# A change to a kernel

A Trainium2 kernel in raw Bass. Each change is traced through the code before it is run; then its result is given, and at the end why.

## The inputs

From the reference program:

~~~python
D_MODEL = 2048
BATCH = 1
SEQ = 256
DEPTH = 1
PLE_DIM = 256
MIX_WIDTH = D_MODEL
LRU_WIDTH = MIX_WIDTH // 2
LRU_BLOCKS = 16
LRU_BLOCK_DIM = LRU_WIDTH // LRU_BLOCKS
CONV_WIDTH = 4
LRU_C = 8.0
HEAD_DIM = 64
N_HEADS = (MIX_WIDTH - LRU_WIDTH) // HEAD_DIM
N_KV = 4
HEADS_PER_KV = N_HEADS // N_KV
KV_W = N_KV * HEAD_DIM
CMP_LEN = 32
CMP_STRIDE = 16
CMP_HIDDEN = 256
SEL_BLOCK = 64
N_SELECT = 16
N_LOCAL_FORCED = 2
WINDOW = 512
Q_BLOCK = 128
SEL_Q_CHUNK = 32
N_BUCKETS = 32
MAX_DISTANCE = 128
D_FF = 4 * D_MODEL
NORM_EPS = 1e-6
NEG_INF = -1e30
FORCE_SCORE = 1e4
IN_SIZES = (LRU_WIDTH, LRU_WIDTH, N_HEADS * HEAD_DIM, KV_W, KV_W, KV_W, KV_W, KV_W, KV_W, 3 * N_HEADS)
IN_DIM = sum(IN_SIZES)
SPLIT_POINTS = tuple(int(v) for v in np.cumsum(IN_SIZES)[:-1])
DEPTH_2 = 2
N_EVEN = (DEPTH_2 + 1) // 2
N_ODD = DEPTH_2 // 2
SB_HEADS = 8
SB_HEAD_DIM = 128
SB_WIDTH = SB_HEADS * SB_HEAD_DIM
SB_BLOCK = 128
GLA_HEADS = 8
GLA_DK = 64
GLA_DV = 128
GLA_GATE_RANK = 16
def setup_inputs(seed=0):
    out = dict(first_inputs(seed))
    for name, value in second_inputs(seed + 1).items():
        if name != "x":
            out[name + "_2"] = value
    return out
def setup_inputs(seed=0):
    import zlib
    import numpy as np
    out = dict(_drawn_inputs(seed))
    spreads = {}
    factors = {'lru_ba': 8.0,
     'lru_bx': 8.0,
     'cmp_pe_k': 4.219,
     'b_gate_2': 2.683,
     'gla_norm_gain_2': 8.0,
     's5_lambda_re_2': 8.0,
     's5_b_re_2': 2.994,
     's5_b_im_2': 3.067,
     's5_c_re_2': 2.982,
     's5_c_im_2': 3.005}
    for name, (base, spread) in spreads.items():
        noise = np.random.default_rng([zlib.crc32(name.encode()), seed]).standard_normal(out[name].shape)
        drawn = base * np.exp(spread * noise) if base else spread * noise
        out[name] = __import__('jax').numpy.asarray(drawn.astype(out[name].dtype))
    for name, factor in factors.items():
        out[name] = (out[name] * factor).astype(out[name].dtype)
    return out
~~~

## The kernel

This version passes the check below. Parts that the changes do not touch are left out, as marked.

~~~python
import numpy as np
import math
from contextlib import ExitStack
import concourse.bass as bass
from concourse import mybir
F32 = mybir.dt.float32
FR = mybir.dt.float32r
ALU = mybir.AluOpType
ACT = mybir.ActivationFunctionType
AX = mybir.AxisListType
P = 128
T = 256
D = 2048
DT = D // P
HALF = 8
EPS = 1e-6
KB = 1024
LT = 8
NH, NG, HD = 16, 4, 64
# ... lines 20 to 42 left out
    at, table = 0, {}
# ... lines 44 to 56 left out
def build(nc, plan, x_t, stream, columns, p_t, lru_w, onehot, rel_bias, toeplitz, sb_mask, gla_masks,
          gate_up, s5_b, s5_c, out):
    PH, NPAIRS = phases(plan)
    sems = {}
    ctx = ExitStack()
    def sem(name):
        if name not in sems:
            sems[name] = ctx.enter_context(nc.semaphore(name))
        return sems[name]
    BASE = 16640
    def at(name, kib, shape, dtype=F32):
        return nc.alloc_sbuf_tensor_at(name, shape, dtype, offset=BASE + int(kib * KB))
    res = at("res", 0, [P, DT, T])
    act = at("act", 16, [P, DT, 2 * T], FR)
    w_raw = at("w_raw", 48, [P, 4, HALF * P])
    w_hi = at("w_hi", 64, [P, 4, HALF * P], FR)
    w_lo = at("w_lo", 80, [P, 4, HALF * P], FR)
    low = at("low", 96, [P, 2, T])
    ev = at("ev", 98, [P, 2, T])
    fv = at("fv", 100, [P, 2, T])
    sg = at("sg", 102, [P, 2, T])
    rms = at("rms", 104, [P, T])
    ssum = at("ssum", 105, [P, T])
    rstd = at("rstd", 106, [P, T])
    cols = at("cols", 107, [P, NCOL])
# ... lines 82 to 87 stand in the diff
    neg_upper = at("neg_upper", 112.25, [P, P])
    A = 112.75
    z = at("z", A, [P, 50, T])
    lru_x = at("lru_x", A + 38, [P, LT, T])
# ... lines 92 to 110 left out
    lru_n = at("lru_n", A + 78, [P, LT, T])
    pt_cmp = at("pt_cmp", A + 46, [NCMP, 2, 2, T])
    stat = at("stat", A + 50, [P, 256])
    bias = at("bias", 16, [P, NH, 384])
# ... lines 115 to 122 stand in the diff
    zs = at("zs", A + 62, [P, 2, 2, 384])
    se = at("se", A + 68, [P, 2, 2, 384])
    sp = at("sp", A + 74, [P, 2, 384])
    sw = at("sw", A + 77, [P, 2, 384])
# ... lines 127 to 165 left out
    def col(name, n=None):
        a, b = COL[name]
        return cols[:, a:b] if n is None else cols[:, a + n:a + n + 1]
    def gain2(layer, which):
        return lambda k: col("norms2", 64 * layer + 16 * which + k)
    bank = [ctx.enter_context(nc.psum_tensor(f"bank{w}", [P, 512], F32)) for w in range(2)]
# ... lines 172 to 188 left out
    NORM = {n: k for k, n in enumerate(order)}
    acts = [n for n in ["in1", "out1", "mlp", "gate", "in2", "out2", "ffn0", "glu", "ffn1"]
            if n in ("mlp", "ffn0", "ffn1") and n in plan
            or n in ("in1", "out1") and "mix1" in plan or n == "gate" and "ple" in plan
            or n in ("in2", "out2") and "mix2" in plan or n == "glu" and "s5" in plan]
    ACTS = {n: k for k, n in enumerate(acts)}
    adds = [n for n in ["post1", "post_mlp", "gate", "post2", "post_ffn0", "post_s5", "post_ffn1"]
            if n in NORM or n == "gate" and "ple" in plan]
    ADDS = {n: DT * (k + 1) for k, n in enumerate(adds)}
    before = {"in1": 0, "mlp": ADDS.get("post1", 0), "gate": ADDS.get("post_mlp", 0),
              "in2": ADDS.get("gate", 0), "ffn0": ADDS.get("post2", 0), "s5": ADDS.get("post_ffn0", 0),
# ... lines 200 to 206 stand in the diff
    SQUARED, n_ = {}, 0
    for name_ in order:
        if not name_.startswith("post"):
            SQUARED[name_] = n_
            n_ += 8 if name_ in ("lru", "nsa") else DT
    YSQ = {name_: k * (2 * (DT - 1) + 1) for k, name_ in enumerate(POSTS)}
    GROUPS, f_no, y_no = [], 0, 0
    for s, sizes, tag in (("mlp", (16,) * FF1_GROUPS, "1_"), ("ffn0", FF2_GROUPS, "2_0_"),
# ... lines 215 to 220 left out
    F_UP2 = min(f0 for (s, g, n, up, down, f0, y0) in GROUPS if s != "mlp")
    half_loaded = [sem(f"half_loaded{q}") for q in range(4)]
    hi_ready, lo_ready = sem("hi_ready"), sem("lo_ready")
    halves_used, low_copied, drained = sem("halves_used"), sem("low_copied"), sem("drained")
    act_hi, act_ready = sem("act_hi"), sem("act_ready")
    squared, y_squares, sum_spread = sem("squared"), sem("y_squares"), sem("sum_spread")
    root_taken, rstd_ready, scaled = sem("root_taken"), sem("rstd_ready"), sem("scaled")
    res_added = sem("res_added")
# ... lines 229 to 235 stand in the diff
    PRIME = 2
    NCONST = 16 * (5 if "mix1" in plan else 2)
    def x_piece(k):
        return sem(f"x_loaded{k // 4}"), 16
    def stream_ready(name):
        return lambda k: (res_added, before[name] - DT + k + 1) if before[name] else x_piece(k)
    def split_pair(i, step, evacuate, last=False):
# ... lines 243 to 250 left out
    def run_phase(eng, name, step, evacuate, unroll=False, behind=None, alone=False, skip=0, tail=None):
        a, b = PH[name]
        a += skip
        end = b == NPAIRS
        if behind:
            looped = LT if a == 0 else 0
            if looped:
                split_pair(0, step, evacuate)
                with eng.Fori(1, looped) as i:
                    split_pair(i, step, evacuate)
            def with_more(i, w):
                (tail if tail and i == b - 1 else evacuate)(i, w)
                behind(2 * (i - a) + w)
            for i in range(a + looped, b):
                split_pair(i, step, with_more, alone and i == b - 1)
            return
        if unroll:
            for i in range(a, b):
                split_pair(i, step, evacuate, i == NPAIRS - 1)
            return
        if a == 0:
            split_pair(0, step, evacuate)
            a = 1
        with eng.Fori(a, b - 1 if end or tail else b) as i:
            split_pair(i, step, evacuate)
        if end or tail:
            split_pair(b - 1, step, tail or evacuate, end)
# ... lines 278 to 287 left out
    def _(sp_eng):
# ... lines 289 to 292 left out
        g0 = PH["glu"][0]
# ... lines 294 to 311 left out
    def _(s):
# ... lines 313 to 321 left out
        def hi(i, q):
            s.wait_ge(half_loaded[q], 16 * (i + 1))
            if not (isinstance(i, int) and i == 0):
                s.wait_ge(halves_used, 4 * i + (q - 3))
            a(w_hi[:, q, :], w_raw[:, q, :], ACT.Copy).then_inc(hi_ready, 1)
        def copy_low(i, w, n=T, src=bank):
            s.wait_ge(halves_used, 4 * i + (2 * w + 2))
            a(low[:, w, 0:n], src[w][:, n:2 * n], ACT.Copy).then_inc(low_copied, 1)
# ... lines 330 to 332 left out
        def norm(name, src, kt, sq_t, width, ready):
            n = NORM[name]
            for k in range(kt if ready else 0):
                s.wait_ge(*ready(k))
                a(sq_t[:, k, :], src[:, k, :], ACT.Square).then_inc(squared, 1)
            s.wait_ge(sum_spread, n + 1)
            a(rms[:, :], m[5][:, 0:T], ACT.Sqrt, bias=eps_col[:, :], scale=1.0 / width).then_inc(root_taken, 1)
        def root(name):
            s.wait_ge(sum_spread, NORM[name] + 1)
            a(rms[:, :], m[5][:, 0:T], ACT.Sqrt, bias=eps_col[:, :], scale=1.0 / D).then_inc(root_taken, 1)
        def root_table():
            a(no_use[:, :], eps_col[:, :], ACT.Sqrt)
# ... lines 345 to 356 left out
        def act_high(name, src, ready):
            for k in range(DT):
                s.wait_ge(*ready(k))
                a(act[:, k, 0:T], src[:, k, :], ACT.Copy).then_inc(act_hi, 1)
        def scaled_ready(name, first=0):
            return lambda k: (scaled, SCALED[name] + k + 1)
# ... lines 363 to 366 left out
        if "mix1" in plan:
# ... lines 368 to 409 left out
            for lo_c, hi_c, off in ((128, 384, 127), (0, 128, 255)):
                src = bass.AP(toeplitz.tensor, off, [[383, P], [384 * P, NH], [1, hi_c - lo_c]])
# ... lines 412 to 462 left out
            for k in range(8):
                s.wait_ge(scaled, SCALED["lru"] + k + 1)
                a(act[:, k, 0:T], lru_n[:, k, :], ACT.Copy).then_inc(act_hi, 1)
            norm("nsa", z[:, 8:16, :], 8, z[:, 24:32, :], LT * P, lambda k: (sem("o_cp"), 8))
            for k in range(8):
                s.wait_ge(scaled, SCALED["nsa"] + k + 1)
                a(act[:, 8 + k, 0:T], z[:, 24 + k, :], ACT.Copy).then_inc(act_hi, 1)
            run_phase(s, "out1", hi, copy_low, tail=low_tail)
        def up1_low(i, w, src=bank):
            copy_low(i, w, src=src)
            s.wait_ge(f_val, 2 * (i - cur[1]) + (w + cur[2] + 1))
            a(fv[:, w, :], fv[:, w, :], ACT.Square).then_inc(sem("f_square"), 1)
            s.wait_ge(sem("f_square"), 2 * (i - cur[1]) + (w + cur[2] + 1))
            a(ffn[:, 2 * (i - cur[1]) + w, 0:T], fv[:, w, :], ACT.Copy).then_inc(f_hi, 1)
        def up2_low(i, w, src=bank):
            copy_low(i, w, src=src)
            if w == 0:
                s.wait_ge(sem("gate_scaled"), (i - cur[1]) + (cur[2] - F_UP2 + 1))
                a(sg[:, 0, :], ev[:, 0, :], ACT.Silu).then_inc(gate_ready, 1)
            else:
                s.wait_ge(f_val, (i - cur[1]) + (cur[2] + 1))
                a(ffn[:, i - cur[1], 0:T], fv[:, 0, :], ACT.Copy).then_inc(f_hi, 1)
        def feed_forward(layer, name, up_low, post, gain):
# ... lines 486 to 491 stand in the diff
                        for w in range(2):
                            up_low(PH[up][0], w, m)
                    run_phase(s, up, hi, up_low, behind=s5_behind if five else None, skip=1 if g == 0 else 0)
                    if g == LAST_GROUP[layer]:
                        root_table()
                    run_phase(s, down, hi, copy_low, behind=s5_behind_down if five else None, alone=five,
                              tail=low_tail if g == LAST_GROUP[layer] else None)
                    if five:
                        s.wait_ge(lo_ready, 4 * PH["glu"][0])
                        s.dma_start(c_raw[:, :, :, :], s5_c).then_inc(sem("c_loaded"), 16)
        cur = [0, 0, 0]
        def s5_behind(u):
            if u == 0:
                if "ffn0" in plan:
                    s.wait_ge(halves_used, 4 * PH["up2_0_2"][0])
                s.dma_start(b_raw[:, :, :, :], s5_b).then_inc(sem("s5_loaded"), 16)
                a(s5t[:, 0, :], col("log_step"), ACT.Exp).then_inc(sem("s5_par"), 1)
# ... lines 509 to 517 left out
        def b_turned(n, dst):
            s.wait_ge(sem("blhs_mm"), n + 1)
            a(dst[:, (n // 4) % 2, 4 * (n % 4):4 * (n % 4) + 4, :], m[n % 4][:, :].rearrange("p (k c) -> p k c", k=4),
              ACT.Copy).then_inc(sem("blhs_cp"), 1)
        def s5_behind_down(u):
            n = u - 8
            if 0 <= n < 8:
# ... lines 525 to 560 stand in the diff
                s.wait_ge(sem("sbv_mm"), n + 1)
                a(sb_v[:, n // 2, 512 * (n % 2):512 * (n % 2) + 512], m[n][:, :], ACT.Copy).then_inc(sem("sbv_cp"), 1)
            def sb_exp(n):
                s.wait_ge(sem("sb_z"), n + 1)
# ... lines 565 to 574 left out
            for n in range(SBH // 2):
# ... lines 576 to 581 left out
                for j in range(2):
                    s.wait_ge(sem("sb_o"), 2 * n + j + 1)
                    a(z[:, 2 * n + j, :], m[4 + j][:, 0:T], ACT.Copy).then_inc(sem("sb_cp"), 1)
# ... lines 585 to 622 left out
        if "s5" in plan:
            norm("s5", res, DT, u5_sq, D, stream_ready("s5"))
            g0 = PH["glu"][0]
# ... lines 626 to 645 left out
            def gelu(b, n):
# ... lines 647 to 649 left out
                for i in range(4):
                    for even in range(2):
                        q0 = 64 * (i % 2) + 32 * even
                        src = (five_a, five_c)[b][2 * n + i // 2][q0:q0 + 32, 0:(k1 - k0) * width].rearrange("p (k c) -> p k c", c=width)
                        if even:
                            first, end, src = 128 * b, 128 * b + 128, src[:, :, 0:64]
                        else:
                            first, end, src = (127, 256, src) if b else (1, 126, src[:, :, 1:64])
# ... lines 658 to 697 left out
    GATES, n_ = {}, 0
    for name_ in PH:
        GATES[name_] = n_
# ... lines 701 to 705 left out
    def _(v):
# ... lines 707 to 712 left out
        def lo(i, q):
            v.wait_ge(hi_ready, 4 * i + (q + 1))
            e.tensor_tensor(w_lo[:, q, :], w_raw[:, q, :], w_hi[:, q, :].bitcast(F32), ALU.subtract).then_inc(lo_ready, 1)
        def drain(i, w, dst, n=T, src=bank):
            v.wait_ge(low_copied, 2 * i + (w + 1))
# ... lines 718 to 724 stand in the diff
            v.wait_ge(rstd_ready, n + 1)
            def scale(k):
                e.scalar_tensor_tensor(y[:, k, :], y[:, k, :], gain(k), rstd[:, :], ALU.mult, ALU.mult).then_inc(y_scaled, 1)
            scale(0)
            for k in range(DT):
                if k + 1 < DT:
                    scale(k + 1)
                v.wait_ge(y_scaled, base + k + 1)
# ... lines 733 to 738 stand in the diff
        def enter_stage(post, post_gain, pre, gain):
            first = PH[FIRST[pre]][0]
            lo(first, 3)
            def low_part(k):
                v.wait_ge(act_hi, DT * ACTS[pre] + k + 1)
                e.scalar_tensor_tensor(act[:, k, T:2 * T], res[:, k, :], gain(k), act[:, k, 0:T].bitcast(F32),
                                       ALU.mult, ALU.subtract).then_inc(act_ready, 1)
# ... lines 746 to 748 left out
            v.wait_ge(root_taken, NORM[pre] + 1)
            e.reciprocal(rms[:, :], rms[:, :]).then_inc(rstd_ready, 1)
            lo(first + 1, 2)
            v.wait_ge(rstd_ready, NORM[pre] + 1)
        def norm(name, src, kt, gain, dst):
            n = NORM[name]
            v.wait_ge(root_taken, n + 1)
            e.reciprocal(rstd[:, :], rms[:, :]).then_inc(rstd_ready, 1)
            v.wait_ge(rstd_ready, n + 1)
            for k in range(kt):
                e.scalar_tensor_tensor(dst[:, k, :], src[:, k, :], gain(k), rstd[:, :],
                                       ALU.mult, ALU.mult).then_inc(scaled, 1)
# ... lines 761 to 765 left out
        def store(name, dst, first=0):
            def evacuate(i, w):
                drain(i, w, dst[:, 2 * (i - PH[name][0]) + w, :])
            return evacuate
        def drain_last(i, dst, add=None):
# ... lines 771 to 912 left out
        def up1(i, w, src=bank):
            drain(i, w, ev[:, w, :], src=src)
            v.wait_ge(drained, 2 * i + (w + 1))
            v.wait_ge(f_ready, 2 * (i - cur[1]) + (w + cur[2] + 1))
            e.scalar_tensor_tensor(fv[:, w, :], ev[:, w, :], 0.0, rms[:, :], ALU.max, ALU.mult).then_inc(f_val, 1)
        def up2(i, w, src=bank):
            drain(i, w, ev[:, w, :], src=src)
            v.wait_ge(drained, 2 * i + (w + 1))
            e.tensor_tensor(ev[:, w, :], ev[:, w, :], rms[:, :], ALU.mult).then_inc(sem(("gate_scaled", "up_scaled")[w]), 1)
            if w == 1:
                v.wait_ge(sem("up_scaled"), (i - cur[1]) + (cur[2] - F_UP2 + 1))
                v.wait_ge(gate_ready, (i - cur[1]) + (cur[4] + 1))
                v.wait_ge(f_ready, (i - cur[1]) + (cur[2] + PRIME))
                e.tensor_tensor(fv[:, 0, :], sg[:, 0, :], ev[:, 1, :], ALU.mult).then_inc(f_val, 1)
        def down_more(i, w):
            v.wait_ge(y_acc, 2 * (i - cur[1]) + (w + cur[3] + 1))
            drain(i, w, ev[:, w, :])
        cur = [0, 0, 0, 0, 0]
        def down_tail(i, w):
# ... lines 932 to 934 left out
            v.wait_ge(y_acc, cur[3] + PRIME)
            drain_last(i, y[:, DT - 1, :], y[:, DT - 1, :])
            square_last()
        cur = [0, 0, 0, 0, 0]
        def feed_forward(layer, name, up_fn, post, post_gain, gain):
            enter_stage(post, post_gain, name, gain)
# ... lines 941 to 946 stand in the diff
                        for w in range(2):
                            up_fn(PH[up][0], w, m)
                    run_phase(v, up, lo, up_fn, behind=s5_behind if five else None, skip=1 if g == 0 else 0)
                    cur[1] = PH[down][0]
                    run_phase(v, down, lo, down_more if g else store(down, y), behind=s5_behind_down if five else None,
                              alone=five, tail=down_tail if g == LAST_GROUP[layer] else None)
        def s5_behind(u):
# ... lines 954 to 957 left out
            if u == 0:
                v.wait_ge(sem("s5_par"), 1)
                e.tensor_tensor(t5(1), t5(0), col("lam_re"), ALU.mult).then_inc(sem("s5_ang"), 1)
# ... lines 961 to 1017 left out
        def bands(q, stage):
            r = q % 2
            dst, c_re, c_im = ((bl_dia, 13, 14), (b_dia, 16, 18))[q // 2]
            for h_ in range(2):
# ... lines 1022 to 1031 left out
                else:
                    v.wait_ge(sem("b_first"), 2 * q + h_ + 1)
                    v.wait_ge(sem("b_second"), 2 * q + h_ + 1)
                    e.tensor_tensor(band, band, b_tmp[pr, :, :], ALU.add if r else ALU.subtract).then_inc(sem("b_done"), 1)
            if stage == 2:
# ... lines 1037 to 1065 stand in the diff
                    v.wait_ge(sem("sb_ex"), 2 * n - 2)
                for j in range(2):
                    v.wait_ge(sem("sb_s"), 2 * n + j + 1)
                    e.scalar_tensor_tensor(zs[:, b, j, :], m[j][:, 0:384], 128 ** -0.5, mask_sb[:, :], ALU.mult, ALU.add).then_inc(sem("sb_zs"), 1)
# ... lines 1070 to 1073 left out
            for k in range(4):
                e.tensor_scalar(gl[:, k, :], bank[k // 2][:, T * (k % 2):T * (k % 2) + T], col("b_gate", k), None, ALU.add).then_inc(sem("gla_gl"), 1)
# ... lines 1076 to 1138 left out
        if "s5" in plan:
# ... lines 1140 to 1207 left out
            def glu(i, w):
                drain(i, w, ev[:, w, :])
                if w == 1:
                    v.wait_ge(drained, 2 * i + 2)
                    v.wait_ge(gate_ready, (i - PH["glu"][0]) + (GATES["glu"] + 1))
                    e.tensor_tensor(y[:, i - PH["glu"][0], :], sg[:, 0, :], ev[:, 1, :], ALU.mult).then_inc(sem("glu_y"), 1)
            def glu_tail(i, w):
                if w == 0:
                    glu(i, w)
                else:
                    drain_last(i, ev[:, 1, :])
                    v.wait_ge(gate_ready, GATES["glu"] + DT)
                    e.tensor_tensor(y[:, DT - 1, :], sg[:, 0, :], ev[:, 1, :], ALU.mult).then_inc(sem("glu_y"), 1)
# ... lines 1221 to 1227 left out
    def _(g):
        e = nc.gpsimd
        e.memset(ones[:, :], 1.0).then_inc(setup, 1)
        e.memset(neg_ones[:, :], -1.0).then_inc(setup, 1)
        e.memset(eps_col[:, :], EPS).then_inc(setup, 1)
        e.memset(ident[:, :], 0.0).then_inc(sem("ident0"), 1)
        g.wait_ge(sem("ident0"), 1)
        e.affine_select(out=ident[:, :], in_=ident[:, :], compare_op=ALU.not_equal, fill=1.0, base=0,
# ... lines 1236 to 1242 stand in the diff
                e.tensor_tensor(act[:, k, T:2 * T], src(k), act[:, k, 0:T].bitcast(F32), ALU.subtract).then_inc(act_ready, 1)
        def s5_zero():
            g.wait_ge(act_ready, DT * (ACTS["ffn0"] + 1))
            e.memset(bl_dia[:, :, :, :], 0.0).then_inc(sem("b_zero"), 1)
        def square_sum(name, begin, ready):
            g.wait_ge(sum_spread, NORM[name])
            e.memset(ssum[:, :], 0.0).then_inc(y_squares, 1)
            for k in range(DT - 1):
# ... lines 1251 to 1253 left out
                e.tensor_tensor(sq[:, k, :], y[:, k, :], y[:, k, :], ALU.mult).then_inc(y_squares, 1)
                g.wait_ge(y_squares, YSQ[name] + 2 * k + 2)
                e.tensor_tensor(ssum[:, :], ssum[:, :], sq[:, k, :], ALU.add).then_inc(y_squares, 1)
        for k in range(0, DT, 4):
            g.wait_ge(*x_piece(k))
        if "mix1" in plan:
# ... lines 1260 to 1263 left out
            square_sum("post1", lambda i, w: None, lambda i, w: (drained, 2 * i + (2 * PH["out1"][0] + w + 1)))
        def feed_forward(layer, name, paired):
            for (s_, gr, n, up, down, f0, y0) in GROUPS:
                if s_ != layer:
                    continue
                def f_low(tile, w):
                    g.wait_ge(f_hi, f0 + 1 + tile)
                    e.tensor_tensor(ffn[:, tile, T:2 * T], fv[:, w, :], ffn[:, tile, 0:T].bitcast(F32), ALU.subtract).then_inc(f_ready, 1)
# ... lines 1272 to 1280 left out
                def accumulate(i, w):
                    g.wait_ge(drained, 2 * i + (2 * PH[down][0] + w + 1))
                    e.tensor_tensor(y[:, 2 * i + w, :], y[:, 2 * i + w, :], ev[:, w, :], ALU.add).then_inc(y_acc, 1)
                if name == "ffn0" and gr == 2:
                    g.wait_ge(halves_used, 4 * PH[down][0])
                    e.memset(b_dia[:, :, :, :], 0.0).then_inc(sem("b_zero"), 1)
                if gr == LAST_GROUP[layer]:
                    square_sum("post_" + name, accumulate, lambda i, w: (y_acc, 2 * i + (PRIME + y0 + w + 1)))
                elif gr:
                    with g.Fori(0, DT // 2) as i:
                        for w in range(2):
                            accumulate(i, w)
# ... lines 1293 to 1308 stand in the diff
                size = 2 << l
                if l >= 2:
                    g.wait_ge(sem("lv_exp"), l - 1)
                cv = cum[:, :, :].rearrange("p k t -> p (k t)").rearrange("p (n b) -> p n b", b=size)
                e.tensor_tensor((dif, dif1)[l % 2][:, :].rearrange("p (n b) -> p n b", b=size), cv,
                                cv[:, :, size // 2 - 1:size // 2].to_broadcast([P, 1024 // size, size]), ALU.subtract).then_inc(sem("lv_sub"), 1)
            act_low("out2", lambda k: z[:, k, :], range(8))
            g.wait_ge(sem("lv_done"), 2 * LEVELS)
            g.wait_ge(sem("gn_si"), 1)
            def gate(k):
                g.wait_ge(sem("gn_o"), k + 1)
                e.tensor_tensor(z[:, 8 + k, :], z[:, 8 + k, :], z[:, 40 + k, :], ALU.mult).then_inc(sem("gn_y"), 1)
# ... lines 1321 to 1333 left out
            square_sum("post2", lambda i, w: None, lambda i, w: (drained, 2 * i + (2 * PH["out2"][0] + w + 1)))
# ... lines 1335 to 1347 left out
    def _(pe):
        mm = nc.tensor.matmul
        def unit(i, w, x, kt, n=T, tile_ready=None, two_back=False):
            if two_back:
                pe.wait_ge(drained, 2 * (i - 1) + (w - 1))
            elif not (isinstance(i, int) and i == 0):
                pe.wait_ge(drained, 2 * i + (w - 1))
            hk = kt // 2
            for h in range(2):
                q = 2 * w + h
                pe.wait_ge(lo_ready, 4 * i + (q + 1))
                for k in range(hk):
                    wt = slice(k * P, (k + 1) * P)
                    if tile_ready:
                        pe.wait_ge(*tile_ready(h * hk + k))
                    mm(bank[w][:, 0:2 * n], w_hi[:, q, wt], x(h * hk + k, 0, 2 * n), start=(h == 0 and k == 0), stop=False)
                for k in range(hk):
                    wt = slice(k * P, (k + 1) * P)
# ... lines 1366 to 1373 stand in the diff
                if k == DT - 1:
                    last.then_inc(sum_spread, 1)
            for h in range(2):
                pe.wait_ge(lo_ready, 4 * i + 3 + h)
                for k8 in range(HALF):
                    k = HALF * h + k8
                    wt = slice(k8 * P, k8 * P + P)
                    pe.wait_ge(act_ready, DT * ACTS[pre] + k + 1)
                    for w in range(2):
                        mm(m[w][:, :], w_hi[:, 2 * w + h, wt], act[:, k, :], start=(k == 0), stop=False)
                    for w in range(2):
# ... lines 1385 to 1397 stand in the diff
                    for w in range(2):
                        unit(i, w, x, kt)
                return
            unit(start, 0, x, kt, tile_ready=tile_ready)
            if behind and start:
                behind(0)
            unit(start, 1, x, kt)
            if behind and start:
                behind(1)
            looped = end if not behind else LT if start == 0 else start + 1
            if looped > start + 1:
                with pe.Fori(start + 1, looped) as i:
                    for w in range(2):
                        unit(i, w, x, kt)
            for i in range(looped, end):
                for w in range(2):
                    unit(i, w, x, kt)
                    behind(2 * (i - start) + w)
        x_act = lambda k, a_, b_: act[:, k, a_:b_]
# ... lines 1417 to 1434 left out
        def norm(name, squares=None, kt=DT):
            if squares is None:
                pe.wait_ge(y_squares, YSQ[name] + 2 * (DT - 1) + 1)
                mm(m[5][:, 0:T], ones[:, :], ssum[:, :], start=True, stop=False)
                pe.wait_ge(last_square, POSTS.index(name) + 1)
                mm(m[5][:, 0:T], ones[:, :], sq[:, DT - 1, :], start=False, stop=True).then_inc(sum_spread, 1)
                return
            for k in range(kt):
                pe.wait_ge(squared, SQUARED[name] + k + 1)
                last = mm(m[5][:, 0:T], ones[:, :], squares[:, k, :], start=(k == 0), stop=(k == kt - 1))
            last.then_inc(sum_spread, 1)
        def act_tile(name):
            return lambda k: (act_ready, DT * ACTS[name] + k + 1)
        pe.wait_ge(setup, 5)
        pe.wait_ge(consts, NCONST)
        if "mix1" in plan:
# ... lines 1451 to 1546 left out
            pe.wait_ge(root_taken, NORM["lru"] + 1)
# ... lines 1548 to 1557 left out
            norm("nsa", z[:, 24:32, :], 8)
            gemm("out1", x_act, 16, act_tile("out1"))
            norm("post1")
        def feed_forward(layer, name):
            for (s_, g_, n, up, down, f0, y0) in GROUPS:
                if s_ != layer:
                    continue
# ... lines 1565 to 1596 stand in the diff
                                               z[:, 16 + 4 * (n % 2) + k, 128 * (n // 2):128 * (n // 2) + 128], ident[:, :])
                last.then_inc(sem("sbv_mm"), 1)
            pe.wait_ge(sem("mix2_loaded"), 32)
            for k in range(4):
                last = mm(bank[k // 2][:, T * (k % 2):T * (k % 2) + T], w_gu[:, 128 * k:128 * k + 128], z[0:16, 48, :], start=True, stop=True)
            last.then_inc(sem("gl_mm"), 1)
            pe.wait_ge(sem("sbv_cp"), 4)
            def sb_scores(n):
                for j in range(2):
# ... lines 1606 to 1609 left out
                    mm(m[j][:, T:384], z[:, 8 + h, 128:T], z[:, h, 128:T], start=True, stop=True).then_inc(sem("sb_s"), 1)
            sb_scores(0)
            for n in range(SBH // 2):
# ... lines 1613 to 1615 left out
                for j in range(2):
# ... lines 1617 to 1620 left out
                    mm(m[2 + j][:, T:384], neg_upper[:, :], sp[:, j, T:384], start=True, stop=True).then_inc(sem("sb_u"), 1)
# ... lines 1622 to 1630 left out
            def gla_scores(it):
# ... lines 1632 to 1647 left out
                for n in range(2 if r == 2 else 4):
                    o = m[2 + it % 2][:, 128 * n:128 * n + 128]
                    if r == 0 and n < 2:
                        src = z[:, 32 + h, 128 * n:128 * n + 128]
                    else:
                        src = v_first[:, it % 2, n, :]
                    last = nc.tensor.transpose(o, src, ident[:, :])
                last.then_inc(sem("gv_mm"), 1)
            def gla_results(it):
# ... lines 1657 to 1662 left out
                for n in range(2 if r == 2 else 4):
                    if r == 0 and n < 2:
                        dst = o[:, 128 * n:128 * n + 128]
                    else:
                        dst = tokens(o[:, 0:T], 2 << (4 * r + n - 2), True)
# ... lines 1668 to 1684 left out
        if "s5" in plan:
# ... lines 1686 to 1695 left out
            def inputs(b):
                for rnd in range(4):
                    dst = (five_a, five_b)[rnd % 2]
# ... lines 1699 to 1716 left out
            def outputs(b):
# ... lines 1718 to 1724 left out
                for kt in range(DT):
# ... lines 1726 to 1731 left out
                    dst, per = (five_c, 7) if b else (five_a, 8)
# ... lines 1733 to 1766 left out
def weight_stream(plan, w):
# ... lines 1768 to 1770 left out
        at = table[name][0] * 4
# ... lines 1772 to 1790 left out
    if "ple" in plan:
        pj = tiles(w["proj"])
        put("proj", pj.reshape(2, 8, P, 2, P).transpose(0, 2, 1, 3, 4).reshape(2, P, 16, P))
        put("gate", tiles(w["gate"]))
# ... lines 1795 to 1822 left out
def kernel(plan=PLAN, **inputs):
# ... lines 1824 to 1863 left out
    lru = np.stack([a["lru_wa"][0], a["lru_wx"][0]]).reshape(2, LT, 2, HD, HD).transpose(2, 3, 0, 1, 4).reshape(P, 2, LT, HD)
# ... lines 1865 to 1880 left out
    args["toeplitz"] = nc.dram_tensor("toeplitz", (NH, P, 384), F32, kind="Internal").ap()
    out = nc.dram_tensor("out", (D, T), F32, kind="ExternalOutput").ap()
    build(nc, plan, out=out, **args)
    r = run(nc, [arrays], core_ids=[0])
    return np.ascontiguousarray(r.results[0]["out"].T)[None]
~~~

## The check

Each version is built for the chip and then run in the instruction-level simulator with its race detector on. The run must end, and the outputs must be finite and agree with the reference within bounds. A version can fail by a data race, a semaphore race, a deadlock, NaN or inf, wrong values, a read of memory that it has not written, or a refusal by the build. The simulator fills memory that was never written with NaN and refuses most reads of bytes that still belong to an earlier tile. The race detector takes semaphore waits and drains, with what follows from them, as order. Queue order serves between TensorE's matmuls and transposes, except in the row-tile case below; on another engine it does not order a compute instruction's write after an earlier compute instruction's read, whatever the distance. It also counts as data races, when nothing orders them, two engines on one PSUM bank and 32-partition quadrant, reads included; two matmuls from different row tiles of one tiling mode into one bank and quadrant; and two Pool instructions in which different Q7 cores both read or both write the same 16 partitions, the cores being counted from each operand's start partition. A wait on an engine's compute instruction covers its earlier compute instructions. Most reads of SBUF or PSUM bytes last written under another tensor's name are refused, padding included.

## Change 1, to the kernel above

~~~diff
--- before.py
+++ after.py
@@ -82,6 +82,7 @@
     eps_col = at("eps_col", 110.5625, [P, 1])
     lru_c = at("lru_c", 110.59375, [P, LT])
     no_use = at("no_use", 110.65625, [P, 1])
+    counted = at("counted", 110.6875, [P, 2])
     ident = at("ident", 110.75, [P, P])
     ones = at("ones", 111.25, [P, P])
     neg_ones = at("neg_ones", 111.75, [P, P])
@@ -115,8 +116,10 @@
     ffn = at("ffn", A, [P, DT, 2 * T], FR)
     y = at("y", A + 38, [P, DT, T])
     sq = at("sq", A + 54, [P, DT, T])
-    p_in = at("p_in", A + 70, [P, 2, T])
-    p_s = at("p_s", A + 72, [P, 2, 2 * T], FR)
+    pj = at("pj", A, [P, DT, T])
+    act_g = at("act_g", A + 54, [P, DT, 2 * T], FR)
+    p_s = at("p_s", A + 86, [P, 2, 2 * T], FR)
+    p_in = at("p_in", A + 90, [P, 2, T])
     mask_sb = at("mask_sb", A + 50, [P, 384])
     w_gu = at("w_gu", A + 52, [16, 512])
     sb_v = at("sb_v", A + 54, [P, 2, 1024])
@@ -200,7 +203,7 @@
               "ffn1": ADDS.get("post_s5", 0)}
     SCALED, n_ = {}, 0
     for name_ in order:
-        if name_ in ("in1", "lru", "nsa", "in2", "s5"):
+        if name_ in ("in1", "lru", "nsa", "s5"):
             SCALED[name_] = n_
             n_ += 8 if name_ in ("lru", "nsa") else DT
     POSTS = [n for n in order if n.startswith("post")]
@@ -229,7 +232,7 @@
     f_val, f_hi, f_ready, y_acc = sem("f_val"), sem("f_hi"), sem("f_ready"), sem("y_acc")
     gate_ready = sem("gate_ready")
     y_scaled, last_square = sem("y_scaled"), sem("last_square")
-    FIRST = {"mlp": "up1_0", "ffn0": "up2_0_0", "ffn1": "up2_1_0"}
+    FIRST = {"gate": "gate", "mlp": "up1_0", "ffn0": "up2_0_0", "ffn1": "up2_1_0"}
     LAST_GROUP = {"mlp": FF1_GROUPS - 1, "ffn0": len(FF2_GROUPS) - 1, "ffn1": len(FF2_GROUPS) - 1}
     scan_step = [sem(f"scan_step{h}") for h in range(2)]
     consts, setup = sem("consts"), sem("setup")
@@ -486,6 +489,11 @@
             enter_stage(post, name, gain)
             for (s_, g, n, up, down, f0, y0) in GROUPS:
                 if s_ == layer:
+                    if layer == "mlp" and g == 0:
+                        s.dma_start(p_in[:, :, :], p_t.rearrange("(k p) t -> p k t", p=P)).then_inc(sem("p_loaded"), 16)
+                    if layer == "mlp" and g == 1:
+                        s.wait_ge(sem("p_loaded"), 16)
+                        a(p_s[:, :, 0:T], p_in[:, :, :], ACT.Copy).then_inc(sem("p_hi"), 1)
                     cur[:] = [n, PH[up][0], f0]
                     five = s_ == "ffn0" and g == 2
                     if g == 0:
@@ -525,36 +533,63 @@
                 b_turned(8 + n, b_lhs)
         if "mlp" in plan:
             feed_forward("mlp", "mlp", up1_low, "post1", lambda k: col("norm_mlp_pre", k))
-            root("post_mlp")
         if "ple" in plan:
-            s.dma_start(p_in[:, :, :], p_t.rearrange("(k p) t -> p k t", p=P)).then_inc(sem("p_loaded"), 16)
-            s.wait_ge(sem("p_loaded"), 16)
-            a(p_s[:, :, 0:T], p_in[:, :, :], ACT.Copy).then_inc(sem("p_hi"), 1)
-            act_high("gate", res, stream_ready("gate"))
-            i0 = PH["proj"][0]
+            i0, g0 = PH["proj"][0], PH["gate"][0]
             hi(i0, 3)
-            for mt in range(DT):
+            def keep_proj(mt):
                 if mt % 4 == 3:
                     s.wait_ge(halves_used, 4 * i0 + mt // 4 + 1)
                 else:
                     s.wait_ge(sem("proj_mm"), mt + 1 - mt // 4)
-                a(low[:, mt % 2, :], bank[mt % 2][:, T:2 * T], ACT.Copy).then_inc(low_copied if mt % 8 == 7 else sem("proj_low"), 1)
+                a(pj[:, mt, :], m[2 + mt % 3][:, 0:T], ACT.Copy).then_inc(sem("proj_cp"), 1)
+                if mt % 4 == 3:
+                    hi(g0, mt // 4)
+            keep_proj(0)
+            keep_proj(1)
+            root("post_mlp")
+            a(counted[:, 0:1], eps_col[:, :], ACT.Copy).then_inc(low_copied, 2)
+            for k in range(DT):
+                if k + 2 < DT:
+                    keep_proj(k + 2)
+                s.wait_ge(res_added, before["gate"] - DT + k + 1)
+                a(act_g[:, k, 0:T], res[:, k, :], ACT.Copy).then_inc(act_hi, 1)
             for q in range(3):
-                hi(i0 + 1, q)
-            def gate_low(i, w):
-                copy_low(i, w)
+                hi(g0 + 1, q)
+            def gate_low(i, w, src=bank):
+                copy_low(i, w, src=src)
                 s.wait_ge(drained, 2 * i + (w + 1))
-                s.wait_ge(sem("ple_used"), 2 * (i - PH["gate"][0]) + (w + 1))
+                u = 2 * (i - g0) + w
+                if u >= 2:
+                    s.wait_ge(sem("ple_gated"), u - 1)
                 a(sg[:, w, :], ev[:, w, :], ACT.Sigmoid).then_inc(gate_ready, 1)
-            run_phase(s, "gate", hi, gate_low)
+            def next_high(k):
+                s.wait_ge(res_added, before["in2"] - DT + k + 1)
+                a(act[:, k, 0:T], res[:, k, :], ACT.Copy, scale=gain2(0, 0)(k)).then_inc(act_hi, 1)
+                a(y[:, k, :], res[:, k, :], ACT.Square).then_inc(squared, 1)
+            def gate_behind(u):
+                if u >= 2:
+                    next_high(u - 2)
+            for w in range(2):
+                gate_low(g0, w, m)
+                gate_behind(w)
+            run_phase(s, "gate", hi, gate_low, behind=lambda u: gate_behind(u + 2), skip=1)
+            root_table()
+            next_high(DT - 2)
+            next_high(DT - 1)
         if "mix2" in plan:
             s.wait_ge(res_added, before["in2"]) if before["in2"] else None
             s.dma_start(mask_sb[:, :], sb_mask[:, 0:384]).then_inc(sem("mix2_loaded"), 16)
             s.dma_start(w_gu[:, :], gate_up).then_inc(sem("mix2_loaded"), 16)
-            norm("in2", res, DT, sq, D, stream_ready("in2"))
-            act_high("in2", sq, scaled_ready("in2"))
-            run_phase(s, "in2", hi, copy_low)
-            s.wait_ge(drained, 2 * PH["in2"][1])
+            a2 = PH["in2"][0]
+            hi(a2, 3)
+            hi(a2 + 1, 0)
+            root("in2")
+            copy_low(a2, 0)
+            hi(a2 + 1, 1)
+            hi(a2 + 1, 2)
+            copy_low(a2, 1)
+            run_phase(s, "in2", hi, copy_low, skip=1)
+            s.wait_ge(sem("z_ready"), 50)
             s.dma_start(masks[:, :, :], gla_masks).then_inc(sem("masks_loaded"), 16)
             a(z[:, 40:48, :], z[:, 40:48, :], ACT.Silu).then_inc(sem("gn_si"), 1)
             for n in range(4):
@@ -718,7 +753,7 @@
             e.tensor_tensor(dst, src[w][:, 0:n], low[:, w, 0:n], ALU.add).then_inc(drained, 1)
         def square_last():
             e.tensor_tensor(sq[:, DT - 1, :], y[:, DT - 1, :], y[:, DT - 1, :], ALU.mult).then_inc(last_square, 1)
-        def add_residual(post, gain, low_part=None):
+        def add_residual(post, gain, low_part=None, between=None):
             n, base = NORM[post], DT * POSTS.index(post)
             v.wait_ge(root_taken, n + 1)
             e.reciprocal(rstd[:, :], rms[:, :]).then_inc(rstd_ready, 1)
@@ -733,6 +768,8 @@
                 e.tensor_tensor(res[:, k, :], res[:, k, :], y[:, k, :], ALU.add).then_inc(res_added, 1)
                 if low_part and k >= 2:
                     low_part(k - 2)
+                if between:
+                    between(k)
             if low_part:
                 low_part(DT - 2)
                 low_part(DT - 1)
@@ -941,6 +978,9 @@
             for (s_, g, n, up, down, f0, y0) in GROUPS:
                 if s_ == layer:
                     v.wait_ge(y_acc, PRIME + y0)
+                    if layer == "mlp" and g == 1:
+                        v.wait_ge(sem("p_hi"), 1)
+                        e.tensor_tensor(p_s[:, :, T:2 * T], p_in[:, :, :], p_s[:, :, 0:T].bitcast(F32), ALU.subtract).then_inc(sem("p_ready"), 1)
                     cur[:] = [n, PH[up][0], f0, y0, GATES[up]]
                     five = s_ == "ffn0" and g == 2
                     if g == 0:
@@ -1037,29 +1077,61 @@
                 v.wait_ge(sem("b_done"), 2 * q + 2)
         if "mlp" in plan:
             feed_forward("mlp", "mlp", up1, "post1", lambda k: col("norm_mix_post", k), lambda k: col("norm_mlp_pre", k))
-            add_residual("post_mlp", lambda k: col("norm_mlp_post", k))
         if "ple" in plan:
-            v.wait_ge(sem("p_hi"), 1)
-            e.tensor_tensor(p_s[:, :, T:2 * T], p_in[:, :, :], p_s[:, :, 0:T].bitcast(F32), ALU.subtract).then_inc(sem("p_ready"), 1)
-            i0 = PH["proj"][0]
+            i0, g0 = PH["proj"][0], PH["gate"][0]
             lo(i0, 3)
-            for mt in range(DT):
-                if mt % 8 == 7:
-                    v.wait_ge(low_copied, 2 * i0 + mt // 8 + 1)
-                else:
-                    v.wait_ge(sem("proj_low"), mt + 1 - mt // 8)
-                e.tensor_tensor(y[:, mt, :], bank[mt % 2][:, 0:T], low[:, mt % 2, :],
-                                ALU.add).then_inc(drained if mt % 8 == 7 else sem("proj_y"), 1)
+            e.memset(counted[:, 1:2], 0.0).then_inc(drained, 2)
+            def gate_part(k):
+                v.wait_ge(act_hi, DT * ACTS["gate"] + k + 1)
+                e.tensor_tensor(act_g[:, k, T:2 * T], res[:, k, :], act_g[:, k, 0:T].bitcast(F32), ALU.subtract).then_inc(act_ready, 1)
+            def gate_weights(k):
+                if k in (3, 6, 9, 12):
+                    lo(g0, k // 3 - 1)
+            add_residual("post_mlp", lambda k: col("norm_mlp_post", k), gate_part, gate_weights)
             for q in range(3):
-                lo(i0 + 1, q)
-            def gate(i, w):
+                lo(g0 + 1, q)
+            def gate(i, w, src=bank):
+                drain(i, w, ev[:, w, :], src=src)
+            def next_low(k):
+                v.wait_ge(act_hi, DT * ACTS["in2"] + k + 1)
+                e.scalar_tensor_tensor(act[:, k, T:2 * T], res[:, k, :], gain2(0, 0)(k), act[:, k, 0:T].bitcast(F32),
+                                       ALU.mult, ALU.subtract).then_inc(act_ready, 1)
+            def add_gated(u):
+                v.wait_ge(gate_ready, GATES["gate"] + u + 1)
+                v.wait_ge(sem("proj_cp"), DT)
+                e.tensor_tensor(pj[:, u, :], pj[:, u, :], sg[:, u % 2, :], ALU.mult).then_inc(sem("ple_gated"), 1)
+                v.wait_ge(sem("ple_gated"), u + 1)
+                e.tensor_tensor(res[:, u, :], res[:, u, :], pj[:, u, :], ALU.add).then_inc(res_added, 1)
+            def gate_behind(u):
+                if u >= 1:
+                    add_gated(u - 1)
+                if u >= 3:
+                    next_low(u - 3)
+            for w in range(2):
+                gate(g0, w, m)
+                gate_behind(w)
+            run_phase(v, "gate", lo, gate, behind=lambda u: gate_behind(u + 2), skip=1)
+            add_gated(DT - 1)
+            for k in range(DT - 3, DT):
+                next_low(k)
+        if "mix2" in plan:
+            def scaled_z(i, w):
                 drain(i, w, ev[:, w, :])
-            run_phase(v, "gate", lo, gate)
-        if "mix2" in plan:
-            norm("in2", res, DT, gain2(0, 0), sq)
-            run_phase(v, "in2", lo, store("in2", z))
+                v.wait_ge(drained, 2 * i + (w + 1))
+                e.tensor_tensor(z[:, 2 * (i - PH["in2"][0]) + w, :], ev[:, w, :], rms[:, :], ALU.mult).then_inc(sem("z_ready"), 1)
+            a2 = PH["in2"][0]
+            lo(a2, 3)
+            lo(a2 + 1, 0)
+            v.wait_ge(root_taken, NORM["in2"] + 1)
+            e.reciprocal(rms[:, :], rms[:, :]).then_inc(rstd_ready, 1)
+            v.wait_ge(rstd_ready, NORM["in2"] + 1)
+            scaled_z(a2, 0)
+            lo(a2 + 1, 1)
+            lo(a2 + 1, 2)
+            scaled_z(a2, 1)
+            run_phase(v, "in2", lo, scaled_z, skip=1)
             v.wait_ge(sem("mix2_loaded"), 32)
-            v.wait_ge(drained, 2 * PH["in2"][1])
+            v.wait_ge(sem("z_ready"), 50)
             def sb_logits(n):
                 b = n % 2
                 if n >= 2:
@@ -1236,7 +1308,6 @@
                         pattern=[[-1, P]], channel_multiplier=1).then_inc(setup, 1)
         e.memset(fv[:, 0, 0:2], 0.0).then_inc(f_ready, PRIME)
         e.memset(fv[:, 0, 2:4], 0.0).then_inc(y_acc, PRIME)
-        e.memset(fv[:, 0, 4:6], 0.0).then_inc(sem("ple_used"), PRIME)
         def act_low(name, src, tiles_=range(DT)):
             for k in tiles_:
                 g.wait_ge(act_hi, DT * ACTS[name] + k + 1)
@@ -1293,16 +1364,15 @@
         if "mlp" in plan:
             feed_forward("mlp", "mlp", False)
         if "ple" in plan:
-            act_low("gate", lambda k: res[:, k, :])
-            with g.Fori(0, DT // 2) as i:
-                for w in range(2):
-                    g.wait_ge(gate_ready, 2 * i + (GATES["gate"] + w + 1))
-                    e.tensor_tensor(y[:, 2 * i + w, :], y[:, 2 * i + w, :], sg[:, w, :], ALU.mult).then_inc(sem("ple_used"), 1)
-                    g.wait_ge(sem("ple_used"), 2 * i + (PRIME + w + 1))
-                    e.tensor_tensor(res[:, 2 * i + w, :], res[:, 2 * i + w, :], y[:, 2 * i + w, :], ALU.add).then_inc(res_added, 1)
+            g.wait_ge(sem("proj_cp"), DT)
+            g.wait_ge(sum_spread, NORM["post_mlp"] + 1)
+            e.memset(ssum[:, :], 0.0).then_inc(sem("in2_sum"), 1)
+            for k in range(DT - 1):
+                g.wait_ge(squared, SQUARED["in2"] + k + 1)
+                g.wait_ge(sem("in2_sum"), k + 1)
+                e.tensor_tensor(ssum[:, :], ssum[:, :], y[:, k, :], ALU.add).then_inc(sem("in2_sum"), 1)
         if "mix2" in plan:
-            act_low("in2", lambda k: sq[:, k, :])
-            g.wait_ge(drained, 2 * PH["in2"][1])
+            g.wait_ge(sem("z_ready"), 50)
             e.memset(one_row[:, :], 1.0).then_inc(sem("one_row"), 1)
             g.wait_ge(sem("gla_cum"), 4)
             for l in range(LEVELS):
@@ -1366,8 +1436,8 @@
                     last = mm(bank[w][:, n:2 * n], w_lo[:, q, wt], x(h * hk + k, 0, n), start=False,
                               stop=(h == 1 and k == hk - 1))
                 last.then_inc(halves_used, 1)
-        def first_pair(pre):
-            i, n = PH[FIRST[pre]][0], NORM[pre]
+        def first_pair(pre, act=act, squares=True):
+            i = PH[FIRST[pre]][0]
             def add_square(k):
                 pe.wait_ge(squared, SQUARED[pre] + k + 1)
                 last = mm(m[5][:, 0:T], ones[:, :], y[:, k, :], start=(k == 0), stop=(k == DT - 1))
@@ -1385,13 +1455,25 @@
                         last = mm(m[w][:, T:2 * T], w_lo[:, 2 * w + h, wt], act[:, k, 0:T], start=False, stop=(k == DT - 1))
                     if k8 == HALF - 1:
                         last.then_inc(halves_used, 1 + 2 * h)
-                    if k:
+                    if k and squares:
                         add_square(k - 1)
-            add_square(DT - 1)
-        def gemm(name, x, kt, tile_ready, behind=None, entered=None):
+            if squares:
+                add_square(DT - 1)
+        def gemm(name, x, kt, tile_ready, behind=None, entered=None, after_first=None):
             start, end = PH[name]
+            if after_first:
+                unit(start, 0, x, kt, tile_ready=tile_ready)
+                after_first()
+                unit(start, 1, x, kt)
+                with pe.Fori(start + 1, end) as i:
+                    for w in range(2):
+                        unit(i, w, x, kt)
+                return
             if entered:
-                first_pair(entered)
+                if entered == "gate":
+                    first_pair(entered, act_g, False)
+                else:
+                    first_pair(entered)
                 for w in range(2):
                     unit(start + 1, w, x, kt, two_back=True)
                 with pe.Fori(start + 2, end) as i:
@@ -1565,32 +1647,36 @@
                 five = s_ == "ffn0" and g_ == 2
                 gemm(up, x_act, 16, act_tile(name), behind=s5_behind if five else None, entered=name if g_ == 0 else None)
                 gemm(down, x_ffn, n, lambda k: (f_ready, PRIME + f0 + k + 1), behind=s5_behind_down if five else None)
-            norm("post_" + name)
+            if name != "mlp":
+                norm("post_" + name)
         if "mlp" in plan:
             feed_forward("mlp", "mlp")
         if "ple" in plan:
             pe.wait_ge(sem("p_ready"), 1)
             i0 = PH["proj"][0]
-            if i0:
-                pe.wait_ge(drained, 2 * i0)
             for mt in range(DT):
                 q = mt // 4
+                if mt == 2:
+                    norm("post_mlp")
                 pe.wait_ge(lo_ready, 4 * i0 + q + 1)
-                if mt >= 2:
-                    if (mt - 2) % 8 == 7:
-                        pe.wait_ge(drained, 2 * i0 + 1)
-                    else:
-                        pe.wait_ge(sem("proj_y"), mt - 1 - (mt >= 9))
+                if mt >= 3:
+                    pe.wait_ge(sem("proj_cp"), mt - 2)
+                dst = m[2 + mt % 3][:, 0:T]
                 for k in range(2):
                     wt = slice((2 * (mt % 4) + k) * P, (2 * (mt % 4) + k + 1) * P)
-                    mm(bank[mt % 2][:, :], w_hi[:, q, wt], p_s[:, k, :], start=(k == 0), stop=False)
-                    last = mm(bank[mt % 2][:, T:2 * T], w_lo[:, q, wt], p_s[:, k, 0:T], start=False, stop=(k == 1))
+                    mm(dst, w_hi[:, q, wt], p_s[:, k, 0:T], start=(k == 0), stop=False)
+                    mm(dst, w_hi[:, q, wt], p_s[:, k, T:2 * T], start=False, stop=False)
+                    last = mm(dst, w_lo[:, q, wt], p_s[:, k, 0:T], start=False, stop=(k == 1))
                 last.then_inc(halves_used if mt % 4 == 3 else sem("proj_mm"), 1)
-            gemm("gate", x_act, 16, act_tile("gate"))
+            gemm("gate", lambda k, a_, b_: act_g[:, k, a_:b_], 16, act_tile("gate"), entered="gate")
         if "mix2" in plan:
-            norm("in2", sq)
-            gemm("in2", x_act, 16, act_tile("in2"))
-            pe.wait_ge(drained, 2 * PH["in2"][1])
+            def in2_norm():
+                pe.wait_ge(sem("in2_sum"), DT)
+                mm(m[5][:, 0:T], ones[:, :], ssum[:, :], start=True, stop=False)
+                pe.wait_ge(squared, SQUARED["in2"] + DT)
+                mm(m[5][:, 0:T], ones[:, :], y[:, DT - 1, :], start=False, stop=True).then_inc(sum_spread, 1)
+            gemm("in2", x_act, 16, act_tile("in2"), after_first=in2_norm)
+            pe.wait_ge(sem("z_ready"), 50)
             for n in range(4):
                 for k in range(4):
                     last = nc.tensor.transpose(m[n][:, 128 * k:128 * k + 128],
~~~

### Trace

Step 1. The hunks, in order.
- `counted` is added at 110.6875 KiB.
- `pj` goes at A and `act_g` at A+54. `p_s` moves to A+86 and `p_in` to A+90.
- SCALED loses in2, and FIRST gains "gate".
- ACT: the `p_in` load and the `p_s` copy move into mlp groups 0 and 1. Projection results go to `pj` from `m[2..4]`, with `root("post_mlp")` in between. `low_copied` is stepped by 2. The gate phase uses behind work (`next_high`), which writes `act`, `y` and `squared`. In2 is rebuilt around `root("in2")`.
- DVE: `add_residual` gains `between`. The low part of `p_s` moves. The gate runs with `gate_part`, `add_gated` and `next_low`. `scaled_z` increments `z_ready`.
- Pool: `ple_used` and `act_low` for gate and in2 go. `ssum` is summed from `y` through `in2_sum`.
- PE: `first_pair` takes other arguments, `gemm` gains `after_first`, the post_mlp norm moves to mt == 2, and the projection uses `m[2 + mt % 3]`.

Step 2. Space. `counted` starts at byte 113344 and takes 8; `no_use` ends at 113316 and `ident` starts at 113408. `p_in` ends at 16640 + 204.75*1024 = 226304, below 229376. Both fit.

Step 3. Do the projection counts close? `proj_mm` rises for mt%4 != 3, so mt=4 waits for 4: mt 0, 1, 2, 4. mt=3 waits for `halves_used` 4*i0+1. PE waits for `proj_cp` mt-2 from mt=3, when bank m[2] holds mt=0 and one copy is needed. mt=15 waits for 13, meaning copy 12, the same bank. Closed.

Step 4. Can ACT, DVE and PE block each other there? PE runs mt 0 and 1, then the norm, which needs only `y_squares` and `last_square`. ACT does `keep_proj(0)`, `keep_proj(1)`, then root. DVE's `lo(g0, 3)` at k=12 needs `hi(g0,3)`, which follows `keep_proj(15)` in ACT trip 13. ACT reaches that after trip 12, which needs 13 residual adds, and DVE has made them before `between(12)`. At k=3, `lo(g0,0)` needs ACT trip 1. No cycle.

Step 5. `low_copied` and `drained` each gain 2 for pair i0, so pair g0 starts at 2*g0. `two_back` at g0+1 waits for 2*g0-1 and 2*g0, both at the memset, which stands behind the down drains. `first_pair` uses m[0] and m[1], whose mlp contents were drained long before. Closed.

Step 6. `act_g` covers A+54..A+86, over `sq`. ACT writes it after `res_added`, which follows `root_taken` and `sum_spread`; that covers PE's and Pool's reads of `sq`. `pj` over `ffn` is written after projection matmuls that follow the last down matmul in PE order. Both hold.

Step 7. Gate loop. ACT at u writes `sg[:, w]` after `ple_gated` u-1, so the u-2 use is done. DVE's drain into `ev[:, w]` at u follows `add_gated(u-2)`, which waited for the sigmoid of u-2. DVE step u waits for `next_high(u-3)`, done at ACT step u-1, which needs `add_gated(u-3)` from DVE step u-2. At u=15, `next_high(13)` runs; 14 and 15 come after the phase. `run_phase` is unrolled because a != 0, so `if u >= 2` sees integers. This part is sound.

Step 8. In2 sum: Pool's memset gives `in2_sum` 1 and 15 adds give 16 = DT, as PE waits. Element 15 is read by PE directly from `y[:, DT - 1, :]`. Counts agree.

Step 9. Who else owns the bytes of `y` now that it holds squares through this sum? `y = at("y", A + 38, [P, DT, T])` covers A+38..A+54, one KiB per tile, so y[12] is A+50..51, y[13] A+51..52, y[14] A+52..53, y[15] A+53..54. `mask_sb` is at A+50, 384*4 = 1.5 KiB: y[12] and half of y[13]. `w_gu` is at A+52, [16, 512], 2 KiB: y[14] and y[15] on partitions 0-15. Before the change the in2 squares were in `sq` at A+54, outside both.

Step 10. Is there a wait before those loads? ACT's order is `next_high(DT - 2)`, `next_high(DT - 1)`, then `s.wait_ge(res_added, before["in2"])`, then `s.dma_start(mask_sb...)` and `s.dma_start(w_gu...)`. `next_high(15)` has already waited for that same `res_added` value, so the wait adds nothing. It does not cover ACT's own Square writes of y[12..15]. It says nothing about Pool's `ssum + y[:, k, :]` for k=12..14, nor about PE's read of y[15] in `in2_norm`. Those reads follow `squared` and `in2_sum`, which ACT does not wait for until `root("in2")`, behind both DMA issues. The diff's context shows these lines unbroken, so no hidden wait lies between.

Step 11. Does a rule save it? A DMA takes no order from ACT's engine completions; the Trainium skill's DMA page says semaphore waits happen on the issuing sequencer before dispatch, and here none names the readers. So the DMA writes and the Square writes, Pool reads and the PE read are unordered on every schedule. On top of that, PE could read y[15] bytes last written as `w_gu`, but that depends on timing.

Step 12. The z writes over y[0..11] and `pj` are later than `root_taken` for in2, hence after the sum; DVE's `next_low(15)` wait covers its own reads of `pj`. No further fault there.

Step 13. Weighing. The certain fault is the overlap of `mask_sb` and `w_gu` with y[12..15] while the squares are live. The detector should name a data race when the loads are issued, ahead of any refused read or wrong value. The forecast is a data race.

Verdict before the run: it fails with a data race (chance of passing: 4 in 100).

### Result

The version failed with a data race.

~~~text
RaceCondition: Single-core race (core 0)
WRITE(mask_sb_102) without proper synchronization with prior op READ(y_96) which is Pool instruction #232, but this WRITE is only synchronized with Pool instructions through #218. The current op is SDMA packets on HWDGE queue of Activation (qActDynamicHW) engines 0,1,2,3,4,5,6,7,8,9,10,11,12,13,14,15 (#14 on engine 0).
Prior Instruction I-9155 :  PL TensorTensor wait:S[in2_sum]>=13 out=[dt.float32@ssum_59_set:[[256, 128], [1, 256]]] in=[dt.float32@ssum_59_set:[[256, 128], [1, 256]], dt.float32@y_96_set+3072:[[4096, 128], [1, 256]]] op=AluOpType.add  update:S[in2_sum]++1
Current Instruction I-1873 : ACT DMACopy wait:S[res_added]>=48 out=[dt.float32@mask_sb_102_set:[[384, 128], [1, 384]]] in=[dt.float32@sb_mask_set:[[512, 128], [1, 384]]] queue=qActDynamicHW mode=Copy oob_is_err=True cce_op=AluOpType.bypass single_packet=False ant_dge_precooked=True  update:S[mix2_loaded]+=16
~~~

## Trying a fix

Steps 9 to 11 found it. `y_96_set+3072` is y[12], the bytes of `mask_sb`; Pool #232, waiting for `in2_sum` 13, reads it. The load's only wait, `res_added` 48, reaches #218. The loads must follow the sum's readers, as `root("in2")` does; `w_gu` over y[14] and y[15] likewise.

~~~diff
--- before.py
+++ after.py
@@ -579,10 +579,10 @@
         if "mix2" in plan:
             s.wait_ge(res_added, before["in2"]) if before["in2"] else None
-            s.dma_start(mask_sb[:, :], sb_mask[:, 0:384]).then_inc(sem("mix2_loaded"), 16)
-            s.dma_start(w_gu[:, :], gate_up).then_inc(sem("mix2_loaded"), 16)
             a2 = PH["in2"][0]
             hi(a2, 3)
             hi(a2 + 1, 0)
             root("in2")
+            s.dma_start(mask_sb[:, :], sb_mask[:, 0:384]).then_inc(sem("mix2_loaded"), 16)
+            s.dma_start(w_gu[:, :], gate_up).then_inc(sem("mix2_loaded"), 16)
             copy_low(a2, 0)
             hi(a2 + 1, 1)
~~~

`root("in2")` waits for `sum_spread`, raised by the matmul that reads y[15]. PE has by then waited for `in2_sum` 16 and all the in2 squares, so Pool's reads and ACT's writes precede both loads. Readers wait for `mix2_loaded` 32 only after the in2 phase, so no cycle arises. z ends at A+50, below both tensors. No count or space total changes. The remaining risk is a second fault in the in2 phase or mix2, which the stopped run never reached. Chance of passing: 86 in 100.

The patched version passed the check.

The run confirms that the patched version passes the simulator check; it was not run on a chip. The patch cures the fault, since `root("in2")` puts both loads behind the readers of `y`. It gives up only the overlap of the loads with the first in2 unit and the in2 sum. Both loads were moved in one patch, so the run does not test the `w_gu` move alone.

## Why change 1 failed

A DMA's write needs synchronization with every earlier read of the same bytes by a compute instruction, under whatever name they were read; the message shows this for `mask_sb` and `y`. Before the change the in2 squares stood in `sq`, and Pool raised `res_added` only after reading `y`, so the same wait did protect the loads.

A chip would be exposed too (not run). The Trainium skill's DMA page puts any semaphore wait on the issuing sequencer before dispatch, and no wait covered that read, so mask values could enter the sum of squares.

The trace in hindsight. The forecast was right, and steps 9 and 10 decided it. One claim in steps 10 and 11 goes too far: for y[12], ACT's own Square write is covered. ACT issues `next_high(12)` before the Sigmoid of u = 15, DVE's `add_gated(15)` waits for that Sigmoid through `gate_ready`, and it then raises `res_added` to its last count. The Square writes of y[13..15] and the Pool and PE reads stay uncovered, so the forecast stands. The failing run does not show the `w_gu` overlap with y[14] and y[15], nor the possible late read by PE from step 11. They follow from the code, and the patched version orders both behind `root("in2")`. Its pass agrees with the closings of steps 2 to 8 and 12.

To carry over. When an intermediate is moved into a reused buffer, list every tensor whose bytes overlap its new tiles, and check that each later write into them is ordered after every read and write of the new data. The count that guarded the old use may no longer cover them.
